# A change to a kernel

A Trainium2 kernel in Tile. Each change is traced through the code before it is run; then its result is given, and at the end why.

## The inputs

From the reference program:

~~~python
D_MODEL = 1024
BATCH = 1
SEQ = 1024
DEPTH = 1
N_MEM = 256
D_MIX = D_MODEL
ML_HEADS = 4
ML_DH = D_MIX // 2 // ML_HEADS
ML_W = ML_HEADS * ML_DH
ML_CHUNK = 64
CONV_W = 4
FX_HEADS = 8
FX_DH = (D_MIX - ML_W) // FX_HEADS
FX_W = FX_HEADS * FX_DH
Q_BLOCK = 128
X_HEADS = 4
X_DH = D_MODEL // X_HEADS
D_FF = 4 * D_MODEL
EPS = 1e-6
IN_SIZES = (2 * ML_W, ML_W, ML_W, ML_HEADS, ML_HEADS, FX_W, FX_W, FX_W, FX_HEADS)
IN_COLS = 4 * ML_W + 2 * ML_HEADS + 3 * FX_W + FX_HEADS
kernel_name = "hymba_mlstm_fox_hybrid"
_drawn_inputs = setup_inputs
def setup_inputs(seed: int = 0) -> dict:
    key = jax.random.key(seed)
    ks = jax.random.split(key, 24)
    f32 = jnp.float32
    def w(k, shape, fan_in):
        return jax.random.normal(k, shape, f32) * (fan_in ** -0.5)
    def gain(k, shape):
        return 1.0 + 0.1 * jax.random.normal(k, shape, f32)
    def small(k, shape):
        return 0.01 * jax.random.normal(k, shape, f32)
    return {
        "x": jax.random.normal(ks[0], (BATCH, SEQ, D_MODEL), f32),
        "mem": jax.random.normal(ks[1], (BATCH, N_MEM, D_MODEL), f32),
        "ln1": gain(ks[2], (DEPTH, D_MODEL)),
        "w_in": w(ks[3], (DEPTH, D_MODEL, IN_COLS), D_MODEL),
        "ml_conv_w": w(ks[4], (DEPTH, CONV_W, 2 * ML_W), CONV_W),
        "ml_conv_b": small(ks[5], (DEPTH, 2 * ML_W)),
        "ml_b_i": small(ks[6], (DEPTH, ML_HEADS)),
        "ml_b_f": 3.0 + 0.1 * jax.random.normal(ks[7], (DEPTH, ML_HEADS), f32),
        "ml_norm": gain(ks[8], (DEPTH, ML_W)),
        "fx_b_f": 3.0 + 0.1 * jax.random.normal(ks[9], (DEPTH, FX_HEADS), f32),
        "w_out": w(ks[10], (DEPTH, D_MIX, D_MODEL), D_MIX),
        "ln_x": gain(ks[11], (DEPTH, D_MODEL)),
        "ln_mem": gain(ks[12], (DEPTH, D_MODEL)),
        "w_xq": w(ks[13], (DEPTH, D_MODEL, D_MODEL), D_MODEL),
        "w_xkv": w(ks[14], (DEPTH, D_MODEL, 2 * D_MODEL), D_MODEL),
        "w_xo": w(ks[15], (DEPTH, D_MODEL, D_MODEL), D_MODEL),
        "ln2": gain(ks[16], (DEPTH, D_MODEL)),
        "w_ff1": w(ks[17], (DEPTH, D_MODEL, D_FF), D_MODEL),
        "w_ff2": w(ks[18], (DEPTH, D_FF, D_MODEL), D_FF),
        "ln_f": gain(ks[19], (D_MODEL,)),
    }
def setup_inputs(seed=0):
    import zlib
    import numpy as np
    out = dict(_drawn_inputs(seed))
    spreads = {}
    factors = {'ml_conv_b': 8.0,
     'ml_b_i': 64.0,
     'ml_b_f': 30.192,
     'fx_b_f': 31.696,
     'ln_x': 5.23,
     'ln_mem': 3.704}
    for name, (base, spread) in spreads.items():
        noise = np.random.default_rng([zlib.crc32(name.encode()), seed]).standard_normal(out[name].shape)
        drawn = base * np.exp(spread * noise) if base else spread * noise
        out[name] = __import__('jax').numpy.asarray(drawn.astype(out[name].dtype))
    for name, factor in factors.items():
        out[name] = (out[name] * factor).astype(out[name].dtype)
    return out
~~~

## The kernel

This version passes the check below. Parts that the changes do not touch are left out, as marked.

~~~python
from contextlib import ExitStack, contextmanager
import numpy as np
import concourse.bass as bass
import concourse.tile as tile
from concourse import mybir
from concourse._compat import with_exitstack
F32 = mybir.dt.float32
F32R = mybir.dt.float32r
AF = mybir.ActivationFunctionType
ALU = mybir.AluOpType
PSUM = bass.MemoryType.PSUM
DRAM = bass.MemoryType.DRAM
COMPUTE = (mybir.EngineType.PE, mybir.EngineType.Activation, mybir.EngineType.DVE, mybir.EngineType.Pool)
P = 128
T = 1024
TH = 512
D = 1024
KT = D // P
NM = 256
MLH = 4
FXH = 8
FXD = 64
XH = 4
DFF = 4096
KX = 1
CA, CB = {0: (2, 2), 1: (1, 2), 2: (1, 4)}[KX]
EPS = 1e-6
BIG = 1e30
def log1p_poly(degree=11):
    n = 400
    t = np.cos(np.pi * (np.arange(n) + 0.5) / n)
    x = (t + 1) / 2
    c = np.polynomial.chebyshev.Chebyshev.fit(x, np.log1p(x) / x, degree - 1, domain=[0, 1])
    return [float(v) for v in c.convert(kind=np.polynomial.Polynomial).coef[::-1]]
@with_exitstack
def hybrid_layer(ctx: ExitStack, tc: tile.TileContext, a: dict, out: bass.AP):
# ... lines 37 to 39 left out
    def name(tag):
        count[0] += 1
        return f"{tag}_{count[0]}"
    pool = ctx.enter_context(tc.tile_pool(name="sb", bufs=1))
    psum = ctx.enter_context(tc.tile_pool(name="ps", bufs=1, space=PSUM))
    scope = []
    def four_banks():
        if scope:
            scope.pop().__exit__(None, None, None)
        scope.append(tc.tile_pool(name=name("four"), bufs=1, space=PSUM))
        return scope[0].__enter__()
    dram = ctx.enter_context(tc.tile_pool(name="dr", bufs=1, space=DRAM))
    def sb(tag, shape, bufs, dt=F32):
        return pool.tile(shape, dt, tag=tag, name=name(tag), bufs=bufs)
    def act(dt=F32R):
        return sb("act", [P, 8, TH], 7, dt)
    def quarters(dt=F32):
        t = act(dt).rearrange("p (i a) b -> p i (a b)", i=4)
        return [t[:, i] for i in range(4)]
    BUFS = dict(a=1, b=2, c=2, d=2, e=2, f=2, p=2, y=1)
    def w4(shape=(P, 1024), dt=F32):
        t = sb("w4", [P, 1024], 5, dt)[: shape[0]]
        return t.rearrange("p (a b) -> p a b", b=shape[2]) if len(shape) == 3 else t
    def z4():
        return sb("z4", [P, T + 3], 2)
    def w2(tag, n=512, dt=F32, p=P):
        return sb("r_" + tag, [P, 512], BUFS[tag], dt)[:p, :n]
    def col(tag, n=1, bufs=3):
        return sb("c_" + tag, [P, 8], bufs)[:, :n]
    PBUFS = dict(sc=3, mm=1, m2=1, tp=2, ov=1)
    four = [four_banks()]
    ctx.callback(lambda: scope.pop().__exit__(None, None, None))
    def ps_tile(tag):
        from_ = four[0] if tag in ("sc", "m2") else psum
        return from_.tile([P, 512], F32, tag=tag, name=name(tag), bufs=PBUFS[tag])
    def two_banks():
        return four[0].tile([P, 1024], F32, tag="pr", name=name("pr"), bufs=2)
    def sc():
        return ps_tile("sc")
    def tp():
        return ps_tile("tp")
    def ov_():
        return ps_tile("ov")
    turn = [0]
    banks = ["mm", "tp", "m2", "tp"]
    def mm():
        tag = banks[turn[0] % len(banks)]
        turn[0] += 1
        return ps_tile(tag)
    def const(n, shape, dt=F32):
        return pool.tile(shape, dt, tag=n, name=n, bufs=1)
# ... lines 91 to 94 left out
    for _ in range(11):
# ... lines 96 to 110 left out
    def split(hi, lo, src, scale=None):
        if scale is None:
            s.activation(hi, src, AF.Copy)
            return v.tensor_tensor(out=lo, in0=src, in1=hi.bitcast(F32), op=ALU.subtract)
        else:
            s.activation(hi, src, AF.Copy, scale=scale)
            return v.scalar_tensor_tensor(out=lo, in0=src, scalar=scale, in1=hi.bitcast(F32), op0=ALU.mult, op1=ALU.subtract)
# ... lines 118 to 120 left out
    def in_order():
        traced = nc.cur_bb.bb.instructions
        last = traced[-1]
        yield
        start = next(k for k in reversed(range(len(traced))) if traced[k] is last) + 1
        for i in traced[start:]:
            if i.engine not in COMPUTE:
                continue
            if i.engine in last_of:
                tc.add_manual_dep(
                    i,
                    last_of[i.engine],
                    mybir.DependencyInfo(mybir.DependencyClass.NoSync, mybir.DependencyReason.DATA),
                    reason="in_order",
                )
            last_of[i.engine] = i.name
    def rotate(*tags):
        spare[tags] = spare.get(tags, -1) + 1
        return w2(tags[spare[tags] % len(tags)])
    def weights(src, n=1024):
        return weight_parts(weight_load(src, n))
    last_raw = []
    def weight_load(src, n=1024):
        raw = sb("wr", [P, 1024], 2)[:, :n]
        last_raw[:] = [load(raw, src)]
        return raw
    def weight_parts(raw):
        n = raw.shape[1]
        hi = sb("wh", [P, 1024], 3, F32R)[:, :n]
        lo = sb("wl", [P, 1024], 3, F32R)[:, :n]
        split(hi, lo, raw)
        return hi, lo
    def mm3(ps, w, x, first, last, more=False):
        nc.tensor.matmul(ps, w[1], x[0], start=first, stop=False, skip_group_check=more)
        nc.tensor.matmul(ps, w[0], x[1], start=False, stop=False, skip_group_check=more)
        nc.tensor.matmul(ps, w[0], x[0], start=False, stop=last, skip_group_check=more)
    def both(pair, f):
        return f(pair[0]), f(pair[1])
    def rsqrt_guess(out_, sums, scale, n, over=None):
        var = col("var", n)
        if over is None:
            v.tensor_scalar(out=var, in0=sums, scalar1=scale, scalar2=EPS, op0=ALU.mult, op1=ALU.add)
        else:
            e = col("t", n)
            v.scalar_tensor_tensor(out=e, in0=over, scalar=EPS, in1=over, op0=ALU.mult, op1=ALU.mult)
            v.scalar_tensor_tensor(out=var, in0=sums, scalar=scale, in1=e, op0=ALU.mult, op1=ALU.add)
        return rsqrt_begin(out_, var, n)
    def rsqrt_begin(out_, var, n):
        y = col("y", n)
        g.tensor_tensor(out=y, in0=var, in1=half[:, :n], op=ALU.pow)
        return lambda: refine(out_, var, y, n)
    def refine(out_, var, y, n):
        t = col("t", n)
        v.tensor_tensor(out=t, in0=y, in1=y, op=ALU.mult)
        v.scalar_tensor_tensor(out=t, in0=t, scalar=-0.5, in1=var, op0=ALU.mult, op1=ALU.mult)
        v.scalar_tensor_tensor(out=out_, in0=t, scalar=1.5, in1=y, op0=ALU.add, op1=ALU.mult)
    def rsqrt_cols(*args):
        rsqrt_guess(*args)()
    def spread(ps, cols, n):
        for t in range(n):
            nc.tensor.matmul(ps[:, t * P : (t + 1) * P], cols[:, t : t + 1].broadcast_to([P, P]), ident, start=True, stop=True)
    def sum_cols(ps, src, n):
        for t in range(n):
            nc.tensor.matmul(ps[:, t : t + 1], src[:, t * P : (t + 1) * P], ones, start=True, stop=True)
    def square_sum(acc, x, first, by=s, add=v):
        sq = acc if first else w2("c")[:, : x.shape[-1]]
        if by is s:
            s.activation(sq, x, AF.Square)
        else:
            by.tensor_tensor(out=sq, in0=x, in1=x, op=ALU.mult)
        if not first:
            add.tensor_tensor(out=acc, in0=sq, in1=acc, op=ALU.add)
    def rsqrt_sums(acc, r, nt, parts=1, bank=None, over=None, how=rsqrt_cols):
        ps = (bank or ov_)()
        for t in range(nt):
            for e in range(parts):
                at = (e * nt + t) * P
                nc.tensor.matmul(ps[:, t : t + 1], acc[:, at : at + P], ones, start=e == 0, stop=e == parts - 1)
        return how(r, ps[:, :nt], 1.0 / D, nt, over)
    rowd = dram.tile([4, T], F32, name="rowd")
    def to_row(dst, cols, n, at, bank=None):
        ps = (bank or ov_)()
        nc.tensor.transpose(ps[:n, :P], cols, ident)
        s.activation(dst[:n, :P], ps[:n, :P], AF.Copy)
        load(at.rearrange("o (t q) -> (o t) q", t=n), dst[:n, :P])
        w = min(dst.shape[1], n * P)
        return load(dst, at[:, :w].broadcast_to([P, w]))
    row = const("row", [P, T])
    rcol = const("rcol", [P, 8])
    def proj(w, x, tiles, kn=KT, order=None, into=None):
        wv = both(w, lambda t: t.rearrange("p (k c) -> p k c", k=kn))
        for half, n in order or [(hf, n) for n in range(tiles) for hf in range(2)]:
            ps = mm() if into is None else into
            for k in range(kn):
                mm3(ps, both(wv, lambda t: t[:, k, n * P : (n + 1) * P]), both(x[half], lambda t: t[:, k]), k == 0, k == kn - 1)
            yield n, half, ps
    VEC = {}
    at = 0
# ... lines 219 to 221 left out
    kxd = dram.tile([XH, P, 2, 2, NM], F32, name="kxd")
    vxd = dram.tile([XH, P, 2, 2, NM], F32, name="vxd")
    hmd = dram.tile([P, 2, KT, NM], F32, name="hmd")
# ... lines 225 to 251 left out
    def mv_of(hd, t):
        return mv[hd // 2][:, t, hd % 2 * 256 : hd % 2 * 256 + 256]
    def mv_sink(t, c, ps):
        o = mv[c][:, t].rearrange("p (h e c) -> p h e c", h=2, e=2)
        split(o[:, :, 0], o[:, :, 1], ps.rearrange("p (h c) -> p h c", h=2), rcol[:, t : t + 1])
    def load_x(hf, i):
        for k in range(4 * i, 4 * i + 4):
            load(xs[hf][k], a["x"][:, k, hf * TH : hf * TH + TH])
    def load_x(hf, k):
        load(xs[hf][k], a["x"][:, k, hf * TH : hf * TH + TH])
    raws = [sb("wr", [P, 1024], 2) for _ in range(2)]
# ... lines 263 to 273 left out
    GC = 16
    WV = 256 + GC
    ws = [(sb("wh", [P, 1024], 3, F32R), sb("wl", [P, 1024], 3, F32R)) for _ in range(2)] + [(w4(dt=F32R), z4()[:, :1024].bitcast(F32R))]
    ws = [both(w, lambda z: z[:, : n * WV].rearrange("p (k c) -> p k c", k=n)) for w, n in zip(ws, (3, 3, 2))]
    tiles = [[ps_tile(t)[:, :WV] for t in ts] for ts in (("mm", "tp", "m2", "tp"), ("sc", "sc", "sc"))]
    def cut_x(hf, k, n=1):
        for c in range(0, TH, TH // n):
            c = slice(c, c + TH // n)
            split(h[hf][0][:, k, c], h[hf][1][:, k, c], xs[hf][k][:, c], vec[:, VEC["ln1"] + k :][:, 0:1])
    def first_values(hf, k, ts):
        w = both(ws[k // 3], lambda z: z[:, k % 3])
        for t in ts:
            mm3(tiles[hf][t], both(h[hf], lambda z: z[:, k, t * P : (t + 1) * P]), w, k == 0, k == KT - 1)
    def cut_w(k):
        w = both(ws[k // 3], lambda z: z[:, k % 3, :256])
        split(*w, raws[k // 4][:, k % 4 * 256 : k % 4 * 256 + 256])
    def cut_gates(i):
        w = both(ws[i], lambda z: z[:, :, 256:])
        split(*w, wg_raw[:, 3 * i : min(3 * i + 3, KT)])
    wide = [w4() for _ in range(3)]
    pairs_ = lambda hf, k: (xa, xb)[hf][:, k - 1 : k + 1].rearrange("p a b -> p (a b)")
    def square_to(t, hf, k):
        return s.activation(t, pairs_(hf, k), AF.Square)
    def add_to(t, u):
        return v.tensor_tensor(out=t, in0=t, in1=u, op=ALU.add)
    small = w4()
    GW = 12
    z, e, q, lf = (small[:, i:j].rearrange("p (t c) -> p t c", c=c) for i, j, c in ((0, 128, GC), (128, 224, GW), (224, 320, GW), (320, 416, GW)))
    def first_sink(hf, t):
        ps = tiles[hf][t]
        mv_sink(4 * hf + t, 0, ps[:, :256])
        v.tensor_scalar(out=z[:, 4 * hf + t], in0=ps[:, 256:], scalar1=rcol[:, 4 * hf + t : 4 * hf + t + 1], scalar2=None, op0=ALU.mult)
# ... lines 306 to 352 left out
    def row_first():
        to_row(row, rcol, 8, rowd[0:1])
# ... lines 355 to 368 left out
    on = w4((GW, T))
    g.memset(on, 1.0)
    rows = dram.tile([MLH, T], F32, name="rows")
    left = dram.tile([MLH, TH], F32, name="left")
    gcol = const("gcol", [P, 8, MLH])
    emc = const("emc", [P, 8, MLH])
    decay = dram.tile([2, 2, GW, T], F32, name="decay")
# ... lines 376 to 399 left out
    def gate_cols():
        for dst, src in ((gcol, rel), (emc, steps)):
            tps = ov_()
            for j in range(8):
                nc.tensor.transpose(tps[:, j * MLH : (j + 1) * MLH], src[0:MLH, j * P : (j + 1) * P], ident[:MLH, :MLH])
            s.activation(dst.rearrange("p a b -> p (a b)"), tps[:, : 8 * MLH], AF.Copy if dst is gcol else AF.Exp, scale=1.0 if dst is gcol else -1.0)
        cut = (w4(dt=F32R)[:GW], w4(dt=F32R)[:GW])
        for sign in range(2):
            split(cut[0], cut[1], cum, 1.0 - 2.0 * sign)
            for p_ in range(2):
                load(decay[sign, p_], cut[p_].bitcast(F32))
    def token_major(w_src, sink, cs=(0, 1), between={}, ready=()):
        for c in cs:
            ws = [both(ready.pop(0) if ready else weights(w_src[c, i]), lambda t: t.rearrange("p (k c) -> p k c", k=4)) for i in range(2)]
            for t in range(8):
                if t in between:
                    between[t]()
                hf, tt = divmod(t, 4)
                ps = mm()[:, 0:256]
                for k in range(KT):
                    x = both(h[hf], lambda z: z[:, k, tt * P : (tt + 1) * P])
                    mm3(ps, x, both(ws[k // 4], lambda z: z[:, k % 4]), k == 0, k == KT - 1)
                sink(t, c, ps)
# ... lines 423 to 426 left out
        for _, hf, ps in proj(w, h, 1):
# ... lines 428 to 438 left out
    def carried(hd, y):
# ... lines 440 to 451 left out
        for j in range(4):
            for t in (kl, kh):
                nc.tensor.matmul(ps[:, 0:256], t[:, j * P : (j + 1) * P], mv_of(hd, j), start=j == 0 and t is kl, stop=j == 3 and t is kh)
        c32 = w2("c", P)
        s.activation(c32, ps[:, P : 2 * P], AF.Copy)
# ... lines 457 to 463 left out
    def carry(hd, q, y, m1, c, n_):
        e = w2("c")
        load(e, rows[hd : hd + 1, TH:].broadcast_to([P, TH]))
        s.activation(e, e, AF.Exp, bias=m1)
        ps = mm()
        mm3(ps, c, both(q, lambda t: t[:, TH:]), True, True)
        num, den = w2("f"), w2("b")
        v.tensor_tensor(out=num, in0=ps, in1=e, op=ALU.mult)
        v.scalar_tensor_tensor(out=den, in0=y[:, TH:], scalar=n_, in1=e, op0=ALU.mult, op1=ALU.mult)
        return num, den
    mix = dram.tile([2, 2, P, KT, TH], F32, name="mix")
    facd = dram.tile([MLH, T], F32, name="facd")
    def ml_head(hd, q, k, og, num1, den1):
# ... lines 477 to 481 left out
        for hf in range(2):
# ... lines 483 to 509 left out
            else:
                nsb = w2("f")
                s.activation(nsb, num, AF.Copy)
                s.activation(sq, num, AF.Square)
            ps = (ov_ if end and hf else sc)()
            sum_cols(ps[:, 0:4], acc, 4)
            sum_cols(ps[:, 4:8], sq, 4)
# ... lines 517 to 528 left out
        at = facd[hd : hd + 1]
        for hf in range(2):
            fb = fbs[hf] or w2("a")
            if hf == 0:
                to_row(fb, fac, 8, at, ov_ if end else sc)
            if hf != end:
                load(fbs[1] or fb, at[:, TH:].broadcast_to([P, TH]))
            yield
            y = nums[hf]
            v.scalar_tensor_tensor(out=y, in0=y, scalar=vec[:, VEC["ml_norm"] + hd : VEC["ml_norm"] + hd + 1], in1=fb, op0=ALU.mult, op1=ALU.mult)
            v.scalar_tensor_tensor(out=y, in0=og[:, hf * TH : hf * TH + TH], scalar=1.0, in1=y, op0=ALU.add, op1=ALU.mult)
            yh, yl = w2("e" if end and hf else "y", dt=F32R), y.bitcast(F32R)
            split(yh, yl, y, 0.5)
            load(mix[hf, 0, :, hd], yh.bitcast(F32))
            load(mix[hf, 1, :, hd], yl.bitcast(F32))
    fqk = dram.tile([2, 2, 4, P, T], F32, name="fqk")
    def fx_project(which, n):
        w = weights(a["w_in"][12 + 4 * which + n])
        for _, hf, ps in proj(w, h, 1):
            lo = w2("p")
            v.scalar_tensor_tensor(out=lo, in0=ps, scalar=1.0 if which else FXD ** -0.5, in1=row[:, hf * TH : hf * TH + TH], op0=ALU.mult, op1=ALU.mult)
            hi = w2("p", dt=F32R)
            split(hi, lo.bitcast(F32R), lo)
            load(fqk[which, 0, n, :, hf * TH : hf * TH + TH], hi.bitcast(F32))
            load(fqk[which, 1, n, :, hf * TH : hf * TH + TH], lo)
    fvd = dram.tile([FXH, P, 8, 2 * FXD], F32, name="fvd")
    def fv_sink(t, c, ps):
        o = rotate("b", "p", "c").bitcast(F32R).rearrange("p (h e c) -> p h e c", h=4, e=2)
        split(o[:, :, 0], o[:, :, 1], ps.rearrange("p (h c) -> p h c", h=4), rcol[:, t : t + 1])
        load(fvd[4 * c : 4 * c + 4, :, t].rearrange("h p c -> p h c"), o.bitcast(F32).rearrange("p h e c -> p h (e c)"))
# ... lines 559 to 572 left out
        for _, hf, ps in proj(weights(a["w_in"][8 + hd]), h, 1):
# ... lines 574 to 581 left out
    def gates_then_memory():
        gate_cols()
        yield from mem_prepare()
# ... lines 585 to 594 left out
    for _ in range(2):
# ... lines 596 to 601 left out
    def fx_load(hd):
        n, e = divmod(hd, 2)
        hs = stacks[hd % 2]
        rng = slice(e * FXD, e * FXD + FXD)
        lo_, up = slice(0, FXD), slice(FXD, P)
        for rows_, i, which, part in ((lo_, 0, 0, 0), (up, 0, 0, 1), (lo_, 1, 1, 0), (up, 1, 1, 0), (up, 2, 0, 0), (up, 3, 1, 1)):
            coming.append((hs[rows_, i], fqk[which, part, n, rng, :]))
        for at_, i, sign in ((0, 2, 0), (32, 3, 1)):
            coming.append((hs[at_ : at_ + 2, i], decay[sign, :, MLH + hd, :]))
    def fx_step():
        if coming:
            dst, src = coming.pop(0)
            load(dst.bitcast(F32), src)
    masks = []
    def mask():
        while masks:
            nc.tensor.matmul(masks.pop(0), identb, causal, start=False, stop=True)
    pair = []
    class Tile:
        def __init__(self, hd, i, pt):
            self.hd, self.i, self.pt = hd, i, pt
            self.wid = (i + 1) * P
            at = i % 2 * TH if i < 4 else P if self.wid == 640 else 0
            cuts = [0, min(self.wid, TH - at % TH)] + [self.wid] * (self.wid > TH - at % TH)
            self.parts = list(zip(cuts, cuts[1:]))
            self.at = at
            self.den = col("den")
            self.top_ = col("mx")
        def score(self, e):
            qs, kh, qs2, kl = (stacks[self.hd % 2][:, i] for i in range(4))
            it = slice(self.i * P, self.wid)
            c0, c1 = self.parts[e]
            c2 = max(c1, c0 + 256)
            if e == 0:
                if self.i > 3 or self.i % 2 == 0:
                    pair[:] = [two_banks()]
                self.ps = pair[0][:, self.at : self.at + self.wid]
                self.bank = pair[0]
            sp = self.bank[:, self.at + c0 : self.at + c2]
            nc.tensor.matmul(sp, qs2[:, it], kl[:, c0:c2], start=True, stop=False)
            nc.tensor.matmul(sp, qs[:, it], kh[:, c0:c2], start=False, stop=c1 < self.wid)
            if c1 == self.wid:
                masks.append(self.ps[:, c1 - P :])
        def top(self):
            v.tensor_reduce(out=self.top_, in_=self.ps, axis=mybir.AxisListType.X, op=ALU.max, negate=True)
        def exp(self):
            s.activation(self.pt, self.ps, AF.Exp, bias=self.top_, accum_out=self.den)
        def scale(self):
            v.reciprocal(self.den, self.den)
            g.tensor_scalar(out=self.pt, in0=self.pt, scalar1=self.den, scalar2=1.0, op0=ALU.mult, op1=ALU.mult)
    cut_turn = [0]
    class Values:
        def __init__(self, hd, hf, j, pts, fv, ov):
            self.hd, self.hf, self.j, self.pts, self.fv, self.ov = hd, hf, j, pts, fv, ov
            self.d0 = max(0, j - 4 * hf)
            self.last = j == 4 * hf + 3
        def turn(self):
            self.ps = tp()
            for d in range(self.d0, 4):
                nc.tensor.transpose(self.ps[:, d * P : (d + 1) * P], self.pts[d][:, self.j * P : (self.j + 1) * P], ident)
                mask()
        def cut(self):
            c = slice(self.d0 * P, TH)
            cut_turn[0] += 1
            if cut_turn[0] % 3:
                self.p = w2("d", dt=F32R), w2("e", dt=F32R)
            else:
                t = w4(dt=F32R)
                self.p = t[:, :TH], t[:, TH:]
            ph, pl = self.p
            if self.d0 == 3:
                for t in self.p:
                    g.memset(t[:, 256:384].bitcast(F32), 0.0)
            split(ph[:, c], pl[:, c], self.ps[:, c])
        def add(self):
            c0 = min(self.d0 * P, 256)
            for t in self.p[::-1]:
                nc.tensor.matmul(self.ov[:, c0:], self.fv[:, self.j], t[:, c0:], start=self.j == 0 and t is self.p[1], stop=self.last and t is self.p[0])
    om = {}
    def fx_close(hd, hf, ov):
        if hd % 2 == 0:
            om[hf] = w2("f")
        rng = slice(hd % 2 * FXD, hd % 2 * FXD + FXD)
        t = w2("c")
        s.activation(t, ov, AF.Copy)
        return lambda: v.tensor_tensor(out=om[hf][rng], in0=t[0:FXD], in1=t[FXD:], op=ALU.add)
    def fx_store(hd, hf):
        hi, lo = w2("y", dt=F32R), om[hf].bitcast(F32R)
        split(hi, lo, om[hf])
        load(mix[hf, 0, :, MLH + hd // 2], hi.bitcast(F32))
        load(mix[hf, 1, :, MLH + hd // 2], lo.bitcast(F32))
    rooms = {}
    def score_parts():
        for hd in range(FXH):
            for hf in range(2):
                if hf:
                    t = act(F32).rearrange("p a b -> p (a b)").rearrange("p (i c) -> p i c", i=4)
                    rooms[hd, hf] = [t[:, d, : (5 + d) * P] for d in range(4)]
                else:
                    t = [w4((P, 2, TH)) for _ in range(2)]
                    rooms[hd, hf] = [t[d // 2][:, d % 2, : (1 + d) * P] for d in range(4)]
                for d in range(4):
                    x = Tile(hd, 4 * hf + d, rooms[hd, hf][d])
                    for e in range(len(x.parts)):
                        yield x, e
            if hd + 2 < FXH:
                fx_load(hd + 2)
    def fv_load(hd):
        t = w4((P, 8, P), F32R)
        load(t.bitcast(F32), fvd[hd])
        return t
    def value_steps():
        fvs = {0: fv_load(0)}
        for hd in range(FXH):
            for hf in range(2):
                ov = ov_()
                for j in range(4 * hf + 4):
                    yield Values(hd, hf, j, rooms[hd, hf], fvs[hd], ov)
                del rooms[hd, hf]
                if hf == 0 and hd + 1 < FXH:
                    fvs[hd + 1] = fv_load(hd + 1)
            del fvs[hd]
    x1d = dram.tile([2, P, KT, TH], F32, name="x1d")
    def mix_load(k0, k1, hf):
        t = act().rearrange("p (e k) c -> p e k c", e=2)
        for p_ in range(2):
            load(t[:, p_, : k1 - k0].bitcast(F32), mix[hf, p_, :, k0:k1])
        return [(t[:, 0, k], t[:, 1, k]) for k in range(k1 - k0)]
    def mix_tile(k, hf):
        t = z4()[:, :T].bitcast(F32R).rearrange("p (e c) -> p e c", e=2)
        for p_ in range(2):
            load(t[:, p_].bitcast(F32), mix[hf, p_, :, k])
        return t[:, 0], t[:, 1]
    late = []
    def key_unit(n):
        def run(ws):
            w = both(ws[0], lambda t: t.rearrange("p (k c) -> p k c", k=KT))
            ps = mm()
            for k in range(KT):
                mm3(ps[:, :NM], both(w, lambda t: t[:, k]), (hm[:, 0, k], hm[:, 1, k]), k == 0, k == KT - 1)
                yield 1.5, k == KT - 1, lambda: sink(ps)
        def sink(ps):
            t = rotate("p", "a").rearrange("p (e c) -> p e c", e=2)
            v.tensor_tensor(out=t[:, 1], in0=ps[:, :NM], in1=row_m, op=ALU.mult)
            def store():
                split(t[:, 0].bitcast(F32R), t[:, 1].bitcast(F32R), t[:, 1])
                load(kxd[n // 2, :, :, n % 2], t)
            return store
        return [a["w_xk"][n]], run
    def value_unit(hd):
        def run(ws):
            ws = [both(w, lambda t: t.rearrange("p (k c) -> p k c", k=4)) for w in ws]
            for t in range(2):
                ps = mm()[:, :NM]
                for k in range(KT):
                    x = (hm[:, 0, k, t * P : (t + 1) * P], hm[:, 1, k, t * P : (t + 1) * P])
                    mm3(ps, x, both(ws[k // 4], lambda z: z[:, k % 4]), k == 0, k == KT - 1)
                    yield 1.5, k == KT - 1, lambda: sink(t, ps)
        def sink(t, ps):
            o = rotate("p", "a").bitcast(F32R).rearrange("p (e c) -> p e c", e=2)
            split(o[:, 0], o[:, 1], ps, rcol_m[:, t : t + 1])
            load(vxd[hd, :, :, t], o.bitcast(F32))
        return [a["w_xv"][hd, i] for i in range(2)], run
    mixes = {}
    def out_unit(hf, n):
        def run(ws):
            if n == 0 and hf == 0 or n == 4 and hf == 0:
                mixes[n // 4] = mix_load(0, MLH, n // 4) + [mix_tile(k, n // 4) for k in range(MLH, MLH + KX)]
            x = rotate("p", "b", "a", "p", "b")
            load(x, a["x"][:, n, hf * TH : hf * TH + TH])
            w = both(ws[0], lambda t: t.rearrange("p (k c) -> p k c", k=MLH + KX))
            ps = mm()
            for k in range(MLH + KX):
                mm3(ps, both(w, lambda t: t[:, k]), mixes[hf][k], k == 0, k == MLH + KX - 1)
                yield 3.0, k == MLH + KX - 1, lambda: sink(x, ps)
        def sink(x, ps):
            v.tensor_tensor(out=x, in0=ps, in1=x, op=ALU.add)
            load(x1d[hf, :, n], x)
        return [a["w_out_a"][n]], run
    units = []
    for n in range(XH):
        units += [key_unit(2 * n), value_unit(n), key_unit(2 * n + 1)]
    units += [out_unit(hf, n) for hf in range(2) for n in range(KT)]
    sources = [(u, src) for u, (srcs, _) in enumerate(units) for src in srcs]
    raws_, cuts_, halves = [], {}, [0]
    def raw_load():
        n = len(raws_)
        if n < len(sources):
            src = sources[n][1]
            raw = sb("wr", [P, 1024], 2)[:, : src.shape[-1]]
            last_raw[:] = [load(raw, src)]
            raws_.append(raw)
    def cut_half():
        n, e = divmod(halves[0], 2)
        raw = raws_[n]
        c = raw.shape[-1]
        if e == 0:
            cuts_.setdefault(sources[n][0], []).append(tuple(sb(t, [P, 1024], 3, F32R)[:, :c] for t in ("wh", "wl")))
        hi, lo = cuts_[sources[n][0]][-1]
        c = slice(e * c // 2, (e + 1) * c // 2)
        s.activation(hi[:, c], raw[:, c], AF.Copy)
        (v if e else g).tensor_tensor(out=lo[:, c], in0=raw[:, c], in1=hi[:, c].bitcast(F32), op=ALU.subtract)
        halves[0] += 1
        if e:
            raw_load()
    def cut_for(u, most=99):
        while most and halves[0] < 2 * len(sources) and sources[halves[0] // 2][0] <= u:
            cut_half()
            most -= 1
    now = [0]
    def filler():
        for u, (srcs, run) in enumerate(units):
            now[0] = u
            cut_for(u)
            yield from run(cuts_.pop(u))
    parts, steps_, fill = score_parts(), value_steps(), filler()
    scored, exped, adds, ended = [], [], [], []
    spent = [0.0]
    LAG, LEAD_ = 2, 13
    stores, topped = [], []
    def slot(values, until):
        with in_order():
            todo_ = [f() for f in late]
            late.clear()
            closing = bool(ended)
            sums = []
            while ended:
                sums.append(fx_close(*ended[0]))
                hd, hf, _ = ended.pop(0)
                if hd % 2:
                    stores.append((hd, hf, True))
            x = next(steps_, None) if values else None
            if x:
                x.turn()
            mask()
            while adds and not closing and len(adds) >= (LAG if x else 1):
                y = adds.pop(0)
                y.add()
                if y.last:
                    ended.append((y.hd, y.hf, y.ov))
                    break
            tops = scored[:]
            scored.clear()
            for t in tops:
                t.top()
            if x:
                x.cut()
                adds.append(x)
            for f in sums:
                f()
            exps = topped[:]
            topped[:] = tops
            for t in exps:
                t.exp()
            while exped:
                exped.pop(0).scale()
            exped.extend(exps)
            fx_step()
            part = next(parts, None)
            if part:
                part[0].score(part[1])
                if part[1] == len(part[0].parts) - 1:
                    scored.append(part[0])
            late.extend(filter(None, todo_))
            if stores and stores[0][2]:
                stores[0] = (*stores[0][:2], False)
            elif stores:
                fx_store(*stores.pop(0)[:2])
            while spent[0] < until:
                step = next(fill, None)
                if step is None:
                    break
                spent[0] += step[0]
                if step[1]:
                    late.append(step[2])
                    break
            n, e = divmod(halves[0], 2)
            if until and n < len(sources) and (e or sum(u >= now[0] for u, _ in sources[:n]) < 3):
                cut_half()
        return x
    fx_load(0)
    fx_load(1)
    while coming:
        fx_step()
    for i in range(LEAD_):
        slot(False, 0)
        if i in (1, 11):
            next(closing, None)
    token_major(a["w_fv"], fv_sink, between={4: lambda: next(closing, None)})
    hm = act().rearrange("p a b -> p (a b)").rearrange("p (e k c) -> p e k c", e=2, k=KT)
    load(hm.bitcast(F32), hmd)
    banks[:] = ["mm"]
    raw_load()
    raw_load()
    RATE, DELAY = 3.6, 3
    n = 0
    while slot(True, max(n - DELAY, 0) * RATE):
        n += 1
        if n == 2:
            cut_for(0)
    while adds or late or ended or stores:
        n += 1
        slot(False, (n - DELAY) * RATE)
    four[0] = four_banks()
    banks[:] = ["mm", "tp", "m2", "tp"]
    for step in fill:
        n, e = divmod(halves[0], 2)
        if n < len(sources) and (e or sum(u >= now[0] for u, _ in sources[:n]) < 3):
            cut_half()
        if step[1]:
            (step[2]() or (lambda: None))()
    mix_fx = [mix_load(MLH + KX, KT, hf) for hf in range(2)]
    h2 = [(act(), act()) for _ in range(2)]
    second_acc = [w2("b") for _ in range(2)]
    mix_done = []
    def full_sink(n, hf, ps):
        hi, lo = h2[hf]
        t = rotate("p", "d", "e")
        with tc.issue_after(last_raw[0].ins):
            load(t, x1d[hf, :, n])
        v.tensor_tensor(out=t, in0=ps, in1=t, op=ALU.add)
        done = load(x1d[hf, :, n], t)
        split(hi[:, n], lo[:, n], t, vec[:, VEC["ln_x"] + n :][:, 0:1])
        square_sum(second_acc[hf], t, n == 0)
        if hf == 1 and n == KT - 3:
            mix_done.append(done)
    def row_second(hf):
        at = slice(hf * TH, hf * TH + TH)
        to_row(row[:, at], rcol[:, 4 * hf : 4 * hf + 4], 4, rowd[2:3, at])
    def out_rest():
        kn = KT - MLH - KX
        for n in range(KT):
            if n % CB == 0:
                w = both(weights(a["w_out_b"][n // CB], kn * CB * P), lambda t: t.rearrange("p (k c) -> p k c", k=kn))
            if n == KT - 1:
                queries.append(weights(a["w_xq"][0]))
            at_ = n % CB * P
            for hf in range(2):
                ps = mm()
                for k in range(kn):
                    mm3(ps, both(w, lambda t: t[:, k, at_ : at_ + P]), mix_fx[hf][k], k == 0, k == kn - 1)
                full_sink(n, hf, ps)
    queries = []
    out_rest()
    def cross_head(hd, hf, oh, ol, first):
        q = []
        for kk in range(2):
            t = [rotate(*tags).bitcast(F32R) for tags in ((("b",), ("c",)), (("p",), ("a", "y")))[kk]]
            for _, _, ps in proj(queries.pop() if queries else weights(a["w_xq"][2 * hd + kk]), h2, 1, order=[(hf, 0)], into=ps_tile(("sc" if first else "mm", "m2")[kk])):
                split(*t, ps, 1.0 / 16.0)
            if first and kk == 0:
                rsqrt_sums(second_acc[0], rcol[:, 0:4], 4)
            q.append(t)
        kx, vx = w4(dt=F32R), w4(dt=F32R)
        with tc.issue_after(mix_done[0].ins):
            load(kx.bitcast(F32), kxd[hd].rearrange("p e k c -> p (e k c)"))
            load(vx.bitcast(F32), vxd[hd].rearrange("p e m c -> p (e m c)"))
        kx, vx = (t.rearrange("p (e k c) -> p e k c", e=2, k=2) for t in (kx, vx))
        vx_parts = (vx[:, 0], vx[:, 1])
        pts = [(w2("d", dt=F32R), w2("e", dt=F32R)) for _ in range(2)]
        pr = z4()[:, :T].rearrange("p (i c) -> p i c", i=4)
        den, rden, mxc = col("den", 4), col("rden", 4), col("mx", 4)
        sps = [sc().rearrange("p (i c) -> p i c", i=2) for _ in range(2)]
        order = [(i, kk) for i in range(4) for kk in range(2)]
        if first:
            order = [(i + e, kk) for i in range(2) for kk in range(2) for e in (0, 2)]
        for i, kk in order:
            sp = sps[i // 2]
            mm3(sp[:, i % 2], both(q[kk], lambda z: z[:, i * P : (i + 1) * P]), (kx[:, 0, kk], kx[:, 1, kk]), kk == 0, kk == 1, first)
            if i % 2 and kk:
                v.tensor_reduce(out=mxc[:, i - 1 : i + 1], in_=sp, axis=mybir.AxisListType.X, op=ALU.max, negate=True)
                v.tensor_tensor(out=mxc[:, i - 1 : i + 1], in0=mxc[:, i - 1 : i + 1], in1=rcol[:, 4 * hf + i - 1 : 4 * hf + i + 1], op=ALU.mult)
        for i in range(4):
            s.activation(pr[:, i], sps[i // 2][:, i % 2], AF.Exp, bias=mxc[:, i : i + 1], scale=rcol[:, 4 * hf + i : 4 * hf + i + 1], accum_out=den[:, i : i + 1])
        v.reciprocal(rden, den)
        for i in range(4):
            g.tensor_scalar(out=pr[:, i], in0=pr[:, i], scalar1=rden[:, i : i + 1], scalar2=1.0, op0=ALU.mult, op1=ALU.mult)
        yield
        for m in range(2):
            ps = tp()
            for i in range(4):
                nc.tensor.transpose(ps[:, i * P : (i + 1) * P], pr[:, i, m * P : (m + 1) * P], ident)
            split(*pts[m], ps)
        for kk in range(2):
            n = 2 * hd + kk
            ov = ov_()
            for m in range(2):
                mm3(ov, both(vx_parts, lambda z: z[:, m, kk * P : (kk + 1) * P]), pts[m], m == 0, m == 1)
            split(oh[:, n], ol[:, n], ov)
    x2d = dram.tile([P, KT // 2, 2, 2, TH], F32, name="x2d")
    ys, free = [[], []], []
    def y_next(hf):
        if not free:
            n = len(ys[0]) + len(ys[1])
            if n < 10:
                x = w4()
                free.extend((x[:, :TH], x[:, TH:]))
            else:
                free.append(w2("def"[(n - 10) % 3]))
        ys[hf].append(free.pop(0))
    NB = 8
    ORDER = ("11", "t1", "t3", "t2", "21", "t4", "22")
    right = [dram.tile([7, P, 2, 2, TH], F32, name=f"right{b}") for b in range(NB - 1)]
    plain = dram.tile([4, P, 2, 2, TH], F32, name="plain")
    cycle = ("sc", "mm", "tp", "sc", "m2", "tp", "sc", "ov")
    def bank():
        turn[0] += 1
        return ps_tile(cycle[turn[0] % 8])
    def sub(out_, x, y, by=v):
        by.tensor_tensor(out=out_, in0=x, in1=y, op=ALU.subtract)
    def h_tile():
        t = act()
        return t[:, 0:4], t[:, 4:8]
    H = {}
    def raw_pair(p_, n0, n1):
        raws = [sb("wr", [P, 1024], 2) if p_ % 2 else z4()[:, :1024] for _ in range(2)]
        for raw, n in zip(raws, (n0, n1)):
            load(raw, a["w_ff1"][n])
        return raws
    todo = [(b, k, 4 * b + k, 4 * b + 2 + k) for b in range(NB) for k in range(2)]
    cuts = {}
    def left_up(p_, group):
        if group == 0:
            raws[p_] = raw_pair(p_, *todo[p_][2:])
        r1, r2 = raws[p_]
        x11, x12, x21, x22 = r1[:, :TH], r1[:, TH:], r2[:, :TH], r2[:, TH:]
        hi, lo = (sb(t, [P, 1024], 3, F32R) for t in ("wh", "wl"))
        if group < 2:
            split(hi, lo, (r1, r2)[group])
        else:
            for c, x in ((slice(0, TH), x12), (slice(TH, 2 * TH), thirds.pop(p_))):
                split(hi[:, c], lo[:, c], x)
        if group == 0:
            h22, l22 = (w2(t, dt=F32R) for t in ("bc" if p_ else "ay"))
            split(h22, l22, x22)
            cuts[p_, 4] = both((h22, l22), lambda t: t.rearrange("p (k c) -> p k c", k=4))
            by = g if p_ > 1 else v
            s3 = thirds[p_] = w2("e") if p_ > 1 else x11
            sub(s3, x11, x21, by)
            by.tensor_tensor(out=x21, in0=x21, in1=x22, op=ALU.add)
            sub(x22, x22, s3, by)
            sub(x12, x12, x22, by)
        for e in range(2):
            cuts[p_, ((1, 2), (5, 6), (3, 7))[group][e]] = both((hi, lo), lambda t: t[:, e * TH : e * TH + TH].rearrange("p (k c) -> p k c", k=4))
        if group == 2:
            del raws[p_]
    raws, thirds = {}, {}
    RIGHTS = {1: "11", 2: "21", 5: "t1", 6: "t2", 3: "22", 7: "t3", 4: "t4"}
    NP = len(todo)
    both_of = lambda p_: [(q_, i) for i in RIGHTS for q_ in (p_, p_ + 1)]
    jobs = both_of(0)
    for p_ in range(2, NP - 1):
        jobs += [(p_, i) for i in (1, 5, 6, 2)] + ([(p_ - 1, 4)] if p_ > 2 else []) + [(p_, 3), (p_, 7)]
    jobs += [(NP - 1, 1), (NP - 1, 6), (NP - 2, 4)] + [(NP - 1, i) for i in (5, 7, 2, 3, 4)]
    GROUP = {1: 0, 2: 0, 5: 1, 6: 1, 7: 2, 3: 2}
    first = {}
    for at, (p_, i) in enumerate(jobs):
        if i in GROUP:
            first.setdefault((p_, GROUP[i]), at)
    prep = sorted(first, key=first.get)
    LEAD = 5
    def prepare(at):
        while prep and first[prep[0]] <= at + LEAD:
            left_up(*prep.pop(0))
    def cut_h(c, hf, ks=range(4)):
        k0 = 4 if c in ("21", "22", "t4") else 0
        for k in ks:
            ins = split(H[c][0][:, k], H[c][1][:, k], ys[hf][k0 + k])
        return ins
    accs = [w2("b") for _ in range(2)]
    inv = gcol.rearrange("p a b -> p (a b)")[:, :8]
    def xo_sink(n, hf, ps):
        t = rotate("p", "y", "a") if hf == 0 else w2("p")
        load(t, x1d[hf, :, n])
        v.tensor_tensor(out=t, in0=ps, in1=t, op=ALU.add)
        load(x2d[:, n // 2, n % 2, hf], t)
        square_sum(accs[hf], t, n == 0)
        y_next(hf)
        v.scalar_tensor_tensor(out=ys[hf][n], in0=t, scalar=vec[:, VEC["ln2"] + n : VEC["ln2"] + n + 1], in1=row[:, hf * TH : hf * TH + TH], op0=ALU.mult, op1=ALU.mult)
    def norm_factors(hf):
        ps = bank()
        sum_cols(ps[:, 0:4], accs[hf], 4)
        c = slice(4 * hf, 4 * hf + 4)
        v.tensor_scalar(out=inv[:, c], in0=ps[:, 0:4], scalar1=1.0 / D, scalar2=EPS, op0=ALU.mult, op1=ALU.add)
        for _ in range(2):
            v.tensor_tensor(out=inv[:, c], in0=inv[:, c], in1=rcol[:, c], op=ALU.mult)
    def first_half(n):
        for _, _, ps in proj(weights(a["w_xo"][n]), os_, 1, order=[(0, 0)]):
            xo_sink(n, 0, ps)
        c = "21" if n > 3 else "11"
        if n % 4 == 0:
            H[c] = h_tile()
        cut_h(c, 0, (n % 4,))
    os_ = []
    for hf in range(2):
        oh, ol = act(), act()
        for hd in range(XH):
            steps = cross_head(hd, hf, oh, ol, first=not (hd or hf))
            next(steps)
            if hf and hd == XH - 1:
                for n in range(3):
                    first_half(n)
            for _ in steps:
                pass
            if hf == 0 and hd < 3:
                ((lambda: rsqrt_sums(second_acc[1], rcol[:, 4:8], 4)), (lambda: row_second(0)), (lambda: row_second(1)))[hd]()
        os_.append((oh, ol))
# ... lines 1109 to 1117 left out
        for _, _, ps in proj(w, os_, 1, order=[(1, 0)]):
# ... lines 1119 to 1124 left out
    def third(k):
        y12, y22 = parts[1][k], parts[3][k]
        sub(y12, y22, y12)
        cut_h("t3", 1, (k,))
    def fourth(k):
        y11, y21 = parts[0][k], parts[2][k]
        sub(y21, y21, y11)
        cut_h("t4", 0, (k,))
    rest = [lambda k=k: cut_h("22", 1, (k,)) for k in range(4)] + [lambda k=k: third(k) for k in range(4)] + [lambda k=k: fourth(k) for k in range(4)]
    def squared(x, y):
        s.activation(x, y, AF.Relu)
        s.activation(x, x, AF.Square)
    unused = []
    class Pair:
        def __init__(self, p_):
            self.p_ = p_
            self.u, self.t = {}, {}
        def add(self, out_, ps, x):
            v.tensor_tensor(out=out_, in0=ps, in1=x, op=ALU.add)
        def run(self, i, l):
# ... lines 1145 to 1149 left out
            for k in range(4):
                mm3(ps, both(l, lambda t: t[:, k]), both(r, lambda t: t[:, k]), i in (1, 5, 6) and k == 0, k == 3, True)
            u = self.u
            if i == 1:
# ... lines 1154 to 1181 left out
    def put(dst, x):
        hi = w2("d", dt=F32R)
        split(hi, x.bitcast(F32R), x)
        load(dst[0], hi.bitcast(F32))
        load(dst[1], x)
# ... lines 1187 to 1190 left out
        def one():
            sub(t1, u12, u11)
            load(to("11")[1], u11)
        def two():
            x = w4()
            t[2], t[4] = x[:, :TH], x[:, TH:]
            sub(t[2], u22, t1)
            sub(u12, u22, u12, g)
            load(to("t1")[1], t1)
        def four():
            sub(t[4], t[2], u["21"])
            put(to("21"), u["21"])
# ... lines 1203 to 1205 left out
    def put_plain(k, pair):
        f = lambda i, hf: lambda: put([plain[2 * i + k, :, p_, hf] for p_ in range(2)], pair.u[f"{i + 1}{hf + 1}"])
        return [f(i, hf) for hf in range(2) for i in range(2)]
    after = [None]
    def left(src):
        q = sb("wr", [P, 1024], 2)
        after[0] = load(q, src)
# ... lines 1213 to 1225 left out
    held = []
    def stretch(n):
        x = x2d[:, n // 2, n % 2].rearrange("p h c -> p (h c)")
        if not held:
            held.append(w4())
            load(held[0], x)
        else:
            t = held.pop()
            v.tensor_tensor(out=t, in0=t, in1=row, op=ALU.mult)
            load(x, t)
# ... lines 1236 to 1238 left out
    for at, (p_, i) in enumerate(jobs):
        prepare(at)
        for _ in range(2 if at < 2 else 1):
            if rest and at:
                rest.pop(0)()
        if at == 6:
            norm_factors(1)
        if at == 30:
            to_row(row, inv, 8, rowd[3:4], bank)
        if at > 31 and at % 8 in (0, 7) and stretches:
            stretch(stretches[0])
            if at % 8 == 7:
                stretches.pop(0)
        if at == len(jobs) - 3:
            lefts = left(a["w_ff2q"][0, 0])
        for _ in range(2 if len(later) > 5 else 1):
            if later:
                later.pop(0)()
        pair = pairs.setdefault(p_, Pair(p_))
        pair.run(i, cuts.pop((p_, i)))
        b, k = todo[p_][:2]
        if i in (7, 4) and b < NB - 1:
            later += put_right(b, k, pair, i == 4)
        elif i == 4:
# ... lines 1263 to 1267 left out
    SEVEN = (1, 5, 7, 6, 2, 4, 3)
    def rights(b, at):
        t = act()
        n = min(2, 7 - at)
        for e in range(n):
            if at:
                load(t[:, 4 * e : 4 * e + 4].bitcast(F32), right[b][at + e].rearrange("p e k c -> p (e k) c"))
            else:
                load(t[:, 4 * e + 2 : 4 * e + 4].bitcast(F32), right[b][e][:, 1])
                whole.append((t[:, 4 * e : 4 * e + 2], t[:, 4 * e + 2 : 4 * e + 4]))
        return {SEVEN[at + e]: (t[:, 4 * e : 4 * e + 2], t[:, 4 * e + 2 : 4 * e + 4]) for e in range(n)}
    whole = []
    def split_whole():
        while whole:
            hi, lo = whole.pop(0)
            split(hi, lo, lo.bitcast(F32))
    x2 = []
    def x2_load(m):
        if m % 2 == 0:
            x2.append(act(F32).rearrange("p (m i h) c -> p m i h c", m=2, i=2))
        load(x2[m // 2][:, m % 2], x2d[:, m])
# ... lines 1289 to 1297 left out
    def distances(op, m):
        x = x2[m // 2][:, m % 2]
        for i, hf in ((0, 1), (1, 0)):
            g.tensor_tensor(out=x[:, i, hf], in0=x[:, i, hf], in1=x[:, 1, 1], op=op)
    for at, (b, m) in enumerate(steps):
        now = lefts
        if m == 0:
            r_now, r = r, {}
        if at + 1 < len(steps):
            b1, m1 = steps[at + 1]
            lefts = left(a["w_ff2q"][b1, m1]) if at else second
# ... lines 1309 to 1318 left out
        held = {}
        for i, of, y, op in ((1, 1, x22, ALU.add), (5, 5, x22, ALU.add), (7, 7, x22, ALU.add), (6, 6, x22, ALU.add), (2, 1, x11, ALU.add), (4, 5, x21, ALU.subtract), (3, 7, x12, ALU.subtract)):
# ... lines 1321 to 1323 left out
            for k in range(2):
                mm3(ps, both(now[i], lambda t: t[:, k]), both(r_now[i], lambda t: t[:, k]), of == i and k == 0, k == 1, True)
            v.tensor_tensor(out=y, in0=y, in1=ps, op=op)
        if b == NB - 2:
# ... lines 1328 to 1336 left out
    def last_weights(i):
        raw = weight_load(a["w_ff2"][i])
        if i < 3:
            w[i] = weight_parts(raw)
        else:
            w[i] = w4(dt=F32R), w4(dt=F32R)
            split(*w[i], raw)
        w[i] = both(w[i], lambda t: t.rearrange("p (k c) -> p k c", k=4))
# ... lines 1345 to 1370 left out
    def next_bank():
        turn[0] += 1
        return ps_tile(tags[turn[0] % 7])
    def part(at, hf, c0, c1):
# ... lines 1375 to 1378 left out
        for n in range(KT):
# ... lines 1380 to 1386 left out
            if n > 1:
                next(ending, None)
            if n == KT - 1 and parts == 2:
                s.activation(acc[:, wid:], y, AF.Square)
            else:
                square_sum(acc[:, :wid], y, n == 0, add=g if at and n < 6 else v)
            s.activation(y, y, AF.Copy, scale=vec[:, VEC["ln_f"] + n :][:, 0:1])
        ending = finish(acc, hf, c0, wid, parts, at == 2)
# ... lines 1395 to 1398 left out
        for _ in ending:
# ... lines 1400 to 1436 left out
def kernel(**inputs):
    import concourse.bacc as _bacc
    from concourse.bass_utils import run_bass_kernel_spmd as _run
    arrays = _layout(inputs)
    nc = _bacc.Bacc("TRN2", target_bir_lowering=False, num_devices=1)
    aps = {n: nc.dram_tensor(n, x.shape, mybir.dt.from_np(x.dtype), kind="ExternalInput").ap() for n, x in arrays.items()}
    out = nc.dram_tensor("out", [P, KT, T], F32, kind="ExternalOutput").ap()
    with tile.TileContext(nc, schedule_with_timeline_sim=True) as tc:
        hybrid_layer(tc, aps, out)
    r = _run(nc, [arrays], core_ids=[0])
    y = r.results[0]["out"]
    return np.ascontiguousarray(y.transpose(2, 1, 0)).reshape(1, T, D)
~~~

## The check

Each version is built for the chip and then run in the instruction-level simulator with its race detector on. The run must end, and the outputs must be finite and agree with the reference within bounds. A version can fail by a data race, a semaphore race, a deadlock, NaN or inf, wrong values, a read of memory that it has not written, or a refusal by the build. The simulator fills memory that was never written with NaN and refuses most reads of bytes that still belong to an earlier tile. Tile gives a tile its slot at its first write; tiles of one tag take their slots in the order in which the code first writes them, while other ready work may be reordered; a deadlock over slots is found when the kernel is built.

## Change 1, to the kernel above

~~~diff
--- before.py
+++ after.py
@@ -849,13 +849,14 @@
                 adds.append(x)
             for f in sums:
                 f()
-            exps = topped[:]
-            topped[:] = tops
-            for t in exps:
-                t.exp()
+            n, e = divmod(halves[0], 2)
+            if until and n < len(sources) and (e or sum(u >= now[0] for u, _ in sources[:n]) < 3):
+                cut_half()
             while exped:
                 exped.pop(0).scale()
-            exped.extend(exps)
+            for t in tops:
+                t.exp()
+            exped.extend(tops)
             fx_step()
             part = next(parts, None)
             if part:
@@ -875,9 +876,6 @@
                 if step[1]:
                     late.append(step[2])
                     break
-            n, e = divmod(halves[0], 2)
-            if until and n < len(sources) and (e or sum(u >= now[0] for u, _ in sources[:n]) < 3):
-                cut_half()
         return x
     fx_load(0)
     fx_load(1)
~~~

### Trace

1. The diff, hunk by hunk.
- Hunk 1: removes the `topped` delay. `t.exp()` runs on `tops` in the slot of `t.top()`, after the `scale()` loop. The `cut_half()` block moves up here. It touches `c_mx`, `c_den` (3 slots each), `pr` (2 tiles of 2 banks), the rooms (`w4` 5 slots, `act` 7) and `wr`, `wh`, `wl`.
- Hunk 2: removes `cut_half()` after the fill loop. No operand, shape or engine changes.

2. Score pipeline by hand. Parts per head: i=0..3 have one each. i=4 has `wid` 640, `at` 128, cuts [0,384,640], so two parts; i=5..7 also two. That makes 12 per head, matching 4+8 value steps. For a tile whose last part is scored in slot s, `top` is in s+1. Before: `exp` s+2, `scale` s+3. After: `exp` s+1, `scale` s+2. Head 0: tile 0 is scored in slot 0, tile 7 in slot 11, scaled in 13. Is the mask in place before `exp`? `mask()` is traced in slot s+1 ahead of `t.top()`, and `exp` reads `bias=self.top_`, a tracked read after write. Closed.

3. Are probabilities scaled before `turn()` reads them? Value step n runs in slot 13+n. Head 0, hf 1 starts at slot 17 and needs tile 7, scaled in 13. Head 7, tile 7 is scored in slot 95, scaled in 97, first read in 13+84+4=101. Every scale moves one slot earlier. `exped` is emptied before `extend(tops)`, so each tile is scaled once and the last is not lost.

4. Does the shared `pr` tile mix tiles 0 and 1? Tile 0 sits at columns 0..256 (bank 0), tile 1 at 512..768 (bank 1). In slot 1, `exp` of tile 0 reads bank 0, then `score` of tile 1 writes bank 1. The Trainium skill, "PSUM — Partial Sum Buffer", states that engines on different banks run clean and that `first_mm` clears only its own bank. The readers of each `pr` tile now come earlier, so release precedes the reuse two allocations later by a wider margin.

5. `c_mx` and `c_den`: first writes are `top` and `exp`, in tile order. `den` lives from s+1 to s+2, so at most two are live out of 3. Rooms are first written one slot earlier. Does `act` overflow? Room (1,1) is first written in slot 18 and room (0,1) lives until slot 24. Two rooms were live before too (19 against 24). Room (2,1) is written in slot 30, after 24. The peak is unchanged.

6. `w4`, 5 slots, first writes in trace order. Head 2, hf 0: A2 (tiles 0,1) is written in slot 25 (before: 26), B2 in 27 (before: 28). Value step n takes a `w4` when (n+1)%3==0: slots 15, 18, 21, 24, 27. Its `add` follows `LAG` 2 slots later, longer while `closing`. `fv1` is loaded in slot 17, `fv0` is read until the add of step 11.
Live in slot 25: A1 (read by steps 12, 13, slots 25, 26), B1 (until slot 28), `fv0`, `fv1`, and the cut tile of slot 24. That is five. A2 is a sixth.

7. Which release does A2 need? `adds` pops before the append when its length is ≥2, so step n is added at n+2. Step 3 is added in slot 18. Slot 19 is `closing`, leaving [4,5,6]. Slot 20 pops 4 and 5, then appends 7. Slot 21 pops 6, and from there step n−2 again: slot 24 pops 9, slot 25 pops 10, slot 26 pops 11. Step 11's add frees `fv0` and the slot-24 cut tile. Earlier cut tiles (steps 2, 5, 8) are freed by slot 23. Before, the `exp` into A2 stood in slot 26 after that add. Now it stands in slot 25 and waits for a release traced in slot 26.

8. Is that a cycle? `in_order` chains each compute engine in trace order. ACT: `exp`(A2) in slot 25. PE after it in slot 25: `score` of head 2 tile 1 (bank 1 of the current pair), filler matmuls. Slot 26 PE: `turn` of step 13, `mask`, add 11. `turn` 13 needs a `tp` slot (2): steps 11 and 12 were cut in slots 24 and 25, before the `exp`. It frees A1 as well. The score and step 11's operands need nothing later on ACT.
Filler matmuls in slot 25 need `mm` (1 slot) and weights. `cut_half` is now before `exp`, which helps. But `cut_for(u)` inside `filler` can trace ACT copies after the stalled `exp`, with PE consumers ahead of `turn` 13. That would close ACT → PE → ACT.

9. Does it trigger? The look-ahead cuts one half per slot up to 3 sources from `now[0]`. A key unit costs 12 (3.3 slots, 2 halves), a value unit 24 (6.7 slots, 4 halves), so cutting outpaces use. `wh`/`wl` slots: with `now[0]` as of the previous fill, the count is equal or more conservative. `cut_for(0)` after n==2 covers unit 0. Starved `cut_for` calls are not expected. One more slot wait: `rotate("p","a")` is written in `late` before the `exp`. DMA loads (`fx_step`, `fv_load` in slot 29) are outside the chain. `fv2` needs a slot in 29: live are `fv1`, A2, B2, cut tile 27; five with it. B2 in slot 27: B1, `fv1`, A2, cut 27, B2 make five.

10. Forecast. No race or value fault appears. The riskiest access is the `exp` into A2, a sixth `w4` tile. It is released by `x.turn()` and `y.add()` of the next slot, which need no later ACT work. `w4` tiles held by left-out lines are not printed. If slots are assigned strictly in trace order, or a filler needs a late cut, the build deadlocks. A pass is somewhat likelier.

Verdict before the run: it passes the check (chance of passing: 57 in 100).

### Result

The version deadlocked.

~~~text
DeadlockException: Deadlock detected!
Tile r_b_1146_6208 (needed by I-6209, InstDMACopy from kernel.py::771) is waiting for a slot of tag 'r_b' of pool 'sb' (bufs=2); all of that tag's slots are held by r_b_1010_5666, r_b_1096_6005.
Tile wr_700_4284 (needed by I-4285, InstDMACopy from kernel.py::792) is waiting for a slot of tag 'wr' of pool 'sb' (bufs=2); all of that tag's slots are held by wr_638_4019, wr_650_4076.
Tile w4_660_4125 (needed by I-4161, InstActivation from kernel.py::648) is waiting for a slot of tag 'w4' of pool 'sb' (bufs=5); all of that tag's slots are held by w4_533_3310, w4_534_3311, w4_586_3818, w4_613_3907, w4_659_4119.
If the tiles on a line above must be live at the same time, raise bufs= for their tag or give some of them another tag.
  line 1442, in kernel: with tile.TileContext(nc, schedule_with_timeline_sim=True) as tc:
~~~

## Why change 1 failed

Another version passed the same check. Against the failing version:

~~~diff
--- before.py
+++ after.py
@@ -817,7 +817,7 @@
     parts, steps_, fill = score_parts(), value_steps(), filler()
     scored, exped, adds, ended = [], [], [], []
     spent = [0.0]
-    LAG, LEAD_ = 2, 13
+    LAG, LEAD_ = 2, 12
     stores, topped = [], []
     def slot(values, until):
         with in_order():
~~~

The message gives the rule: a tile waits while all `bufs=5` slots of `w4` are held. Removing `topped` moves `t.exp()` one slot earlier against the value steps.

Head 2's tile 0 is scored in slot 24, so its `exp` (likely I-4161, into `w4_660`) is traced in slot 25. The five holders are likely head 1's rooms (533, 534), `fv_load(0)`, `fv_load(1)` and step 11's `cut` tile (659, named just before 660). The first releases are `x.turn()` of step 13 and `y.add()` of step 11, both in slot 26. `in_order` puts them on PE behind slot 25's `score`.

The message does not name the edge back to ACT. It is likely that `score`: tile 1 writes the `pr` tile that the stalled `exp` reads. The Trainium skill, "PSUM — Partial Sum Buffer", says different banks run clean, so such an edge would be the builder's (not run). The `wr` and `r_b` lines likely follow from the stall.

In the original kernel `topped` put this `exp` in slot 26, after both releases. `LEAD_` 12 moves both into slot 25, ahead of the `exp`, and so cures the overflow. The build yields no program.

On a chip. The build stops while the instructions are being ordered, so no program exists and nothing reaches a chip.

The trace in hindsight. Step 6 counted correctly: "That is five. A2 is a sixth." Step 7 saw that the release is traced a slot later.

Step 8 likely went wrong here: "The score and step 11's operands need nothing later on ACT." It examined only the operands that `score` reads. It leaned on step 4, which closed the shared `pr` tile with the chip's bank rule, and that rule does not settle what the builder orders. The diff reverses a printed order: `exp` of tile 0 used to follow `score` of tile 1 and now precedes it on the same tile, ahead of `turn` 13 on the chained PE.

Step 10 forecast a pass on unknown builder behaviour, although the overflow itself was certain. Its claim that `x.turn()` and `y.add()` "need no later ACT work" left out the PE work chained ahead of them in slot 25; the deadlock shows that the releases could not be reached without the stalled `exp`.

The second suspicion, a late `cut_for(u)`, does not occur there: unit 1 spans `spent` 12 to 36 and slot 25 stops at 33. The passing version keeps the moved `cut_half()`. The remaining counts hold.

To carry over. When a change shortens one stage of a pipeline whose engines are chained in trace order, count the tag's live tiles at each moved first write. If the count exceeds `bufs` and the release is traced later, treat deadlock as the leading forecast unless every chained instruction up to that release is shown to need neither the stalled one nor anything chained behind it.
